# A change to a kernel

A Trainium2 kernel in Tile. Each change is traced through the code before it is run; then its result is given, and at the end why.

## The inputs

From the reference program:

~~~python
D_MODEL = 1024
BATCH = 1
SEQ = 2048
DEPTH = 1
HEAD_DIM = 64
MIX_WIDTH = D_MODEL
FOX_HEADS = (MIX_WIDTH // 2) // HEAD_DIM
SWA_Q_HEADS = (MIX_WIDTH // 2) // HEAD_DIM
SWA_KV_HEADS = 2
SWA_GROUP = SWA_Q_HEADS // SWA_KV_HEADS
WINDOW = 128
Q_BLOCK = 128
ROPE_THETA = 10000.0
RMS_EPS = 1e-6
FOX_W = FOX_HEADS * HEAD_DIM
SWA_W = SWA_Q_HEADS * HEAD_DIM
SWA_KV_W = SWA_KV_HEADS * HEAD_DIM
IN_SIZES = (FOX_W, FOX_W, FOX_W, FOX_HEADS, FOX_W, SWA_W, SWA_KV_W, SWA_KV_W, SWA_W)
IN_WIDTH = FOX_W * 4 + FOX_HEADS + SWA_W * 2 + SWA_KV_W * 2
kernel_name = "hybrid_fox_swa_sink_parallel_heads"
_drawn_inputs = setup_inputs
def setup_inputs(seed: int = 0) -> dict:
    key = jax.random.key(seed)
    ks = jax.random.split(key, 12)
    x = jax.random.normal(ks[0], (BATCH, SEQ, D_MODEL), jnp.float32)
    c = jax.random.normal(ks[1], (BATCH, D_MODEL), jnp.float32)
    positions = jnp.broadcast_to(jnp.arange(SEQ, dtype=jnp.int32)[None, :], (BATCH, SEQ))
    w_ada = jax.random.normal(ks[2], (DEPTH, D_MODEL, 3 * D_MODEL), jnp.float32) * (0.5 * D_MODEL ** -0.5)
    b_ada = jax.random.normal(ks[3], (DEPTH, 3 * D_MODEL), jnp.float32) * 0.02
    g_pre = 1.0 + 0.1 * jax.random.normal(ks[4], (DEPTH, D_MODEL), jnp.float32)
    w_in = jax.random.normal(ks[5], (DEPTH, D_MODEL, IN_WIDTH), jnp.float32) * D_MODEL ** -0.5
    b_fgate = jax.random.uniform(ks[6], (DEPTH, FOX_HEADS), jnp.float32, 1.0, 4.0)
    sinks = jax.random.normal(ks[7], (DEPTH, SWA_Q_HEADS), jnp.float32)
    w_out = jax.random.normal(ks[8], (DEPTH, MIX_WIDTH, D_MODEL), jnp.float32) * MIX_WIDTH ** -0.5
    g_post = 1.0 + 0.1 * jax.random.normal(ks[9], (DEPTH, D_MODEL), jnp.float32)
    return {"x": x, "c": c, "positions": positions, "w_ada": w_ada, "b_ada": b_ada,
            "g_pre": g_pre, "w_in": w_in, "b_fgate": b_fgate, "sinks": sinks,
            "w_out": w_out, "g_post": g_post}
def setup_inputs(seed=0):
    import zlib
    import numpy as np
    out = dict(_drawn_inputs(seed))
    spreads = {}
    factors = {'sinks': 8.0}
    for name, (base, spread) in spreads.items():
        noise = np.random.default_rng([zlib.crc32(name.encode()), seed]).standard_normal(out[name].shape)
        drawn = base * np.exp(spread * noise) if base else spread * noise
        out[name] = __import__('jax').numpy.asarray(drawn.astype(out[name].dtype))
    for name, factor in factors.items():
        out[name] = (out[name] * factor).astype(out[name].dtype)
    return out
~~~

## The kernel

This version passes the check below. Parts that the changes do not touch are left out, as marked.

~~~python
import math
from contextlib import ExitStack
import concourse.bass as bass
import concourse.tile as tile
from concourse import mybir
from concourse.bass_isa import ReduceOp
from concourse.masks import make_identity
from concourse._compat import with_exitstack
F32 = mybir.dt.float32
F16 = mybir.dt.float16
BF16 = mybir.dt.bfloat16
I32 = mybir.dt.int32
# ... lines 13 to 15 left out
P = 128
S = 2048
D = 1024
KT = D // P
NB = S // P
CH = 512
NCH = S // CH
# ... lines 23 to 26 left out
VB = P + 8
# ... lines 28 to 35 left out
def hybrid_layer(
    ctx: ExitStack,
# ... lines 38 to 51 left out
):
    nc = tc.nc
    V, A, G, PE, SP = nc.vector, nc.scalar, nc.gpsimd, nc.tensor, nc.sync
    xs, os_ = x[0], out[0]
    w_ada0, w_in0, w_out0 = w_ada[0], w_in[0], w_out[0]
    DRAM = bass.MemoryType.DRAM
    PSUM = bass.MemoryType.PSUM
    dram = ctx.enter_context(tc.tile_pool(name="dram", bufs=1, space=DRAM))
    bkx = ExitStack()
    ps_bk = bkx.enter_context(tc.tile_pool(name="ps_bk", bufs=1, space=PSUM, reuse_waits="tile"))
    psx = ExitStack()
    ps_x = psx.enter_context(tc.tile_pool(name="ps_x", bufs=5, space=PSUM, reuse_waits="tile"))
    const = ctx.enter_context(tc.tile_pool(name="const", bufs=1))
    small = ctx.enter_context(tc.tile_pool(name="small", bufs=4))
    o_d = [dram.tile([CH, D], F32, name=f"o_d{t}") for t in range(NCH)]
    z_d = dram.tile([KT, P, S], F32, name="z_d")
# ... lines 68 to 74 left out
    def rsqrt_mean(dst, ss, n):
        v = sm(n, "rs_v")
        V.tensor_scalar(v[:], ss, 1.0 / D, EPS, op0=ALU.mult, op1=ALU.add)
        y = sm(n, "rs_y")
        h = small.tile([P, n], I32, tag="rs_h", name="rs_h")
        V.tensor_scalar(h[:], v[:].bitcast(I32), 1, None, op0=ALU.logical_shift_right)
        V.tensor_scalar(y[:].bitcast(I32), h[:], -1, 0x5F3759DF, op0=ALU.mult, op1=ALU.add)
        V.tensor_scalar(v[:], v[:], -0.5, None, op0=ALU.mult)
        for it in range(3):
            t = sm(n, "rs_t")
            if n == 1:
                V.scalar_tensor_tensor(t[:], y[:], y[:], v[:], op0=ALU.mult, op1=ALU.mult)
            else:
                V.tensor_tensor(t[:], y[:], y[:], op=ALU.mult)
                V.tensor_tensor(t[:], t[:], v[:], op=ALU.mult)
            y2 = dst if it == 2 else sm(n, "rs_y")
            V.scalar_tensor_tensor(y2[:], t[:], 1.5, y[:], op0=ALU.add, op1=ALU.mult)
            y = y2
    def root_scale(dst, ss):
        h = small.tile([P, 1], I32, tag="rs_h", name="sc_h")
# ... lines 95 to 100 stand in the diff
    wpq = right.enter_context(tc.tile_pool(name="wpq", bufs=1, side="right"))
    mxp = right.enter_context(tc.tile_pool(name="mxp", bufs=3, side="right"))
    early = ExitStack()
    def early_pool(name, bufs):
        return early.enter_context(tc.tile_pool(name=name, bufs=bufs, side="right", reuse_waits="tile"))
    xin, hst, vbw = early_pool("xin", 4), early_pool("hst", 3), early_pool("vbw", 1)
# ... lines 107 to 113 stand in the diff
    wmx = const.tile([P, 32], F32, name="wmx")
    wmt = [const.tile([P, 32], F32, name=f"wmt{n}") for n in range(2)]
    V.memset(wmx[:], 0.0)
    Gp = const.tile([P, KT], F32, name="Gp")
    Shp = const.tile([P, KT], F32, name="Shp")
    ident = const.tile([P, P], F32, name="ident")
    identh = const.tile([P, P], F16, name="identh")
    lift = const.tile([P, 1], F32, name="lift")
    pfl = const.tile([P, 1], F32, name="pfl")
    csum = const.tile([P, 8, NB], F32, name="csum")
    dmask = const.tile([P, P], BF16, name="dmask")
    triu = const.tile([P, P], F32, name="triu")
    ones = const.tile([P, P], F32, name="ones")
    sil = const.tile([P, KT], F32, name="sil")
    kf = const.tile([P, 1], F32, name="kf")
    mxs = const.tile([P, 4], F32, name="mxs")
    bmask = const.tile([P, 2 * P], F32, name="bmask")
# ... lines 131 to 134 left out
    wsc = const.tile([P, KT], F32, name="wsc")
# ... lines 136 to 141 left out
    held, order_ = set(), [0, 1, 2]
# ... lines 143 to 155 left out
    def after(n, f):
        late.append([n, f])
# ... lines 158 to 165 left out
    def w_load(key, pieces, eng=None):
        width = VB if key == "vb" else P
        raw = (vbw if key == "vb" else wpool).tile([P, KT, width], F32, tag="wraw", name=f"wr_{key}")
        o = 0
        for col0, n in pieces:
            (eng or G).dma_start(raw[:, :, o:o + n], w_in0[:, col0:col0 + n].rearrange("(k p) n -> p k n", p=P))
            o += n
        wq[key] = [raw]
    def w_max(key):
# ... lines 175 to 178 left out
        def put():
            G.dma_start(md[:].rearrange("(b j) o -> b (j o)", b=4),
                    mt[:].rearrange("(b r) j -> b r j", b=4)[:, 0, :])
            wq[key].append(md)
        if lag[0]:
            after(lag[0], put)
        else:
            put()
    def w_back(key):
        mxr = mxp.tile([P, P], F32, tag="mxr", name="mxr")
        G.dma_start(mxr[:], wq[key].pop().rearrange("p o -> (p o)").partition_broadcast(P))
        wq[key].append(mxr)
    def w_scale(key):
        floor = key[:2] == "qk"
        raw, mxr = wq[key]
        if key in first:
# ... lines 195 to 205 left out
        wq[key] = [raw, pw, sw]
    def w_high(key):
        raw, pw, sw = wq[key]
        width = VB if key == "vb" else P
        pool = vbw if key == "vb" else wpq if key[0] in "qk" else wpool
        whl = pool.tile([P, 2, KT, width], F16, tag="whl", name=f"wh_{key}")
        A.activation(whl[:, 0], raw[:], AF.Identity, scale=sw[:])
        wq[key].append(whl)
    def w_low(key, part, parts=2):
        raw, pw, sw, whl = wq[key]
        ks = slice(KT * part // parts, KT * (part + 1) // parts)
        V.scalar_tensor_tensor(whl[:, 1, ks], raw[:, ks], sw[:], whl[:, 0, ks], op0=ALU.mult, op1=ALU.subtract)
        if part == parts - 1:
# ... lines 219 to 225 left out
    scl, isc, czs, kaps = {}, {}, {}, {}
    def col(name):
        return const.tile([P, 1], F32, name=name)
    def w_done(key):
        kind, j = key[:2], key[2:]
        pw = pws[key]
        if kind == "qk":
# ... lines 233 to 243 left out
        else:
            czs[key] = col(f"cz_{key}")
            V.tensor_scalar(czs[key][:], pw[:], pH[:], 2.0 ** -29, op0=ALU.mult, op1=ALU.mult)
            n = int(j) + (4 if kind == "zb" else 0)
            V.tensor_tensor(fac8[:, n:n + 1], kaps["vb" if kind == "zb" else f"va{j}"][:], czs[key][:], op=ALU.mult)
    def pieces(key):
# ... lines 250 to 252 left out
        if kind == "qk":
            return [(OFF_QA + j * 64, 64), (OFF_KA + j * 64, 64)]
        return [({"qb": OFF_QB, "kb": OFF_KB, "va": OFF_VA, "za": OFF_ZA, "zb": OFF_ZB}[kind] + j * P, P)]
    def proj_units(key, ci, evac):
        st_ = {}
        def unit(k):
            if k == 0:
                st_[0] = bank(True)
            whl, ps = wq[key], bk[st_[0]][:]
            for n, (a, b) in enumerate(((0, 0), (0, 1), (1, 0))):
                PE.matmul(ps, whl[:, a, k, :], hT[ci][:, b, k, :],
                          start=(k == 0 and n == 0), stop=(k == KT - 1 and n == 2))
            if k == KT - 1:
                evac(ps, lambda: release(st_[0]))
        return [lambda k=k: unit(k) for k in range(KT)]
    def value_units(key, ci, dst):
        st_ = {}
        def unit(n_):
            if n_ == 0:
                st_[0] = bank(True)
            whl, ps = wq[key], bk[st_[0]][:]
            u = n_ // 2
            for k in range(4 * (n_ % 2), 4 * (n_ % 2) + 4):
                for n, (a, b) in enumerate(((0, 0), (1, 0), (0, 1))):
                    PE.matmul(ps[:, u * P:(u + 1) * P], hT[ci][:, a, k, u * P:(u + 1) * P], whl[:, b, k, :],
                              start=(k == 0 and n == 0), stop=(k == KT - 1 and n == 2))
            if n_ == 7:
                hi, lo = dst()
                pv4 = ps.rearrange("p (t h d) -> p t h d", t=4, h=2)
                after(1, lambda: A.activation(hi, pv4, AF.Copy, scale=PS_SCALE))
                def low():
                    for h in range(2):
                        V.scalar_tensor_tensor(lo[:, :, h], pv4[:, :, h], PS_SCALE, hi[:, :, h],
                                               op0=ALU.mult, op1=ALU.subtract)
                    release(st_[0])
                after(2, low)
# ... lines 289 to 308 stand in the diff
        else:
            xt[t] = (xlate["pool"] if t >= 12 else xin).tile([P, D], F32, tag="xt", name=f"xt{t}")[:]
        SP.dma_start(xt[t], xs[t * P:(t + 1) * P, :])
    def squares(ci, us=range(4)):
        if ci not in rstd:
            rstd[ci] = sm(4, "ss"), sm(4, "rst")
        for u in us:
            junk = hst.tile([P, D], BF16, tag="junk", name="junk", bufs=1)
            A.activation(junk[:], xt[ci * 4 + u], AF.Square, accum_out=rstd[ci][0][:, u:u + 1])
    def root(ci):
        ss, rst = rstd[ci]
        rsqrt_mean(rst, ss[:], 4)
    def normal(ci, us=range(4)):
        for u in us:
            t, r = ci * 4 + u, rstd[ci][1][:, u:u + 1]
            if ci == 0 or (ci == 1 and u % 2):
                A.activation(xt[t], xt[t], AF.Copy, scale=r)
            else:
                V.tensor_scalar(xt[t], xt[t], r, None, op0=ALU.mult)
    def turn(ci, k):
        px = ps_x.tile([P, CH], F32, tag="x", name="px")
        for u in range(4):
            PE.transpose(px[:, u * P:(u + 1) * P], xt[ci * 4 + u][:, k * P:(k + 1) * P], ident[:])
        hf = hst.tile([P, CH], F32, tag="hf", name="hf")
        hi, lo = hT[ci][:, 0, k, :], hT[ci][:, 1, k, :]
        high = k % 2 == 0 if ci else k in (0, 4)
        def scaled():
            for dst in ([hi] if high else []) + [hf[:]]:
                A.activation(dst, px[:], AF.Identity, scale=Gp[:, k:k + 1], bias=Shp[:, k:k + 1])
        def split():
            if not high:
                V.tensor_copy(hi, hf[:])
            V.tensor_tensor(lo, hf[:], hi, op=ALU.subtract)
        return scaled, split
    def turn_x(ci, k):
        scaled, split = turn(ci, k)
        after(1, scaled)
        after(2, split)
    def spread(g):
        gr, gc = slice(32 * g, 32 * g + 32), slice(g * CH, (g + 1) * CH)
        for r in range(4):
            rr = slice(32 * r, 32 * r + 32)
            SP.dma_start(cosT[rr, gc], cs_[gr, :])
            SP.dma_start(sinT[rr, gc], (sp_ if r % 2 else sn_)[gr, :])
    start = ExitStack()
    st = start.enter_context(tc.tile_pool(name="start", bufs=1, reuse_waits="tile"))
    wad = start.enter_context(tc.tile_pool(name="wad", bufs=8, reuse_waits="tile"))
    with tc.manual_schedule():
        rows = st.tile([P, P], F32, name="rows")
        posi = st.tile([P, CH], I32, name="posi")
        ifr = st.tile([P, 1], F32, name="ifr")
        A.dma_start(ifr[:], inv_freq)
        for g in range(4):
            A.dma_start(posi[32 * g:32 * g + 32, :], positions[0, g * CH:(g + 1) * CH].partition_broadcast(32))
# ... lines 363 to 365 left out
        SP.dma_start(rows[0:8], c[0].rearrange("(k p) -> k p", p=P))
        SP.dma_start(rows[8:16], g_pre[0].rearrange("(k p) -> k p", p=P))
        SP.dma_start(rows[16:40], b_ada[0].rearrange("(k p) -> k p", p=P))
        wa = {}
        def load_ada(half, k):
            wa[half, k] = wad.tile([P, D], F32, tag="wa", name=f"wa{half}{k}")
            SP.dma_start(wa[half, k][:], w_ada0[k * P:(k + 1) * P, half * D:(half + 1) * D])
# ... lines 373 to 375 left out
        for key in first[:2]:
            w_load(key, pieces(key))
        G.dma_start(snk[:], sinks[0].partition_broadcast(P))
        G.dma_start(bfg[:], b_fgate[0].partition_broadcast(P))
        V.tensor_copy(identh[:], ident[:])
        PE.transpose(bk[0][:, :P], rows[:], ident[:])
        cols = st.tile([P, 40], F32, name="cols")
        V.tensor_copy(cols[:], bk[0][:, :40])
        th = st.tile([P, KT], F32, name="th")
        A.activation(th[:], cols[:, 0:8], AF.Tanh, scale=0.5)
        hc = st.tile([P, KT], F32, name="hc")
        V.tensor_scalar(hc[:], cols[:, 0:8], 0.5, None, op0=ALU.mult)
        V.scalar_tensor_tensor(sil[:], th[:], 1.0, hc[:], op0=ALU.add, op1=ALU.mult)
        silb = st.tile([P, KT, 32], F32, name="silb")
        V.tensor_copy(silb[:], sil[:].unsqueeze(2).broadcast_to([P, KT, 32]))
        sel = st.tile([P, P], F32, name="sel")
# ... lines 392 to 395 left out
        arow = [st.tile([P, D], F32, name=f"arow{n}") for n in range(2)]
# ... lines 397 to 402 left out
        def ada_row(half, n):
            A.activation(arow[half][:, n * CH:(n + 1) * CH], pm[half][n][:], AF.Copy)
# ... lines 405 to 412 left out
        zero = st.tile([P, 2 * P], F32, name="zero")
        V.memset(zero[:], 0.0)
        bm1 = st.tile([P, 2 * P], F32, name="bm1")
        G.affine_select(bm1[:], zero[:], [[-1, 2 * P]], ALU.is_ge, NEG, base=P, channel_multiplier=1)
        G.affine_select(bmask[:], bm1[:], [[1, 2 * P]], ALU.is_ge, NEG, base=-1, channel_multiplier=-1)
        dm32 = st.tile([P, P], F32, name="dm32")
        G.affine_select(dm32[:], zero[:, :P], [[-1, P]], ALU.is_ge, NEG, base=0, channel_multiplier=1)
        G.affine_select(triu[:], ones[:], [[1, P]], ALU.is_ge, 0.0, base=0, channel_multiplier=-1)
        ang = st.tile([P, CH], F32, name="ang")
        kh = st.tile([P, CH], F32, name="kh")
        kl = st.tile([P, CH], F32, name="kl")
# ... lines 424 to 430 left out
        V.tensor_tensor(kl[:], kl[:], kh[:], op=ALU.subtract)
        rest, parts = TWO_PI, []
        for _ in range(3):
            e = math.floor(math.log2(rest))
            q = 2.0 ** (e - 11)
            part = math.floor(rest / q) * q
            parts.append(part)
            rest -= part
        for part in parts:
            for kk in (kh, kl):
                V.scalar_tensor_tensor(ang[:], kk[:], -part, ang[:], op0=ALU.mult, op1=ALU.add)
# ... lines 442 to 446 left out
        A.activation(sp_[:], ang[:], AF.Sin)
        V.scalar_tensor_tensor(kh[:], ang[:], -1.0, ang[:], op0=ALU.mult, op1=ALU.max)
        V.tensor_scalar(kh[:], kh[:], -1.0, math.pi / 2, op0=ALU.mult, op1=ALU.add)
        A.activation(cs_[:], kh[:], AF.Sin)
        A.activation(sn_[:], sp_[:], AF.Copy, scale=-1.0)
        A.activation(dmask[:], dm32[:], AF.Copy)
        def col8(name):
            return st.tile([P, KT], F32, name=name)
# ... lines 455 to 458 left out
        w_load("zb0", pieces("zb0"), SP)
        for t in range(4, 8):
            load_x(t)
        w_load("zb1", pieces("zb1"), SP)
        for k in range(0, KT, 2):
            ada_two(1, k)
        mx3 = st.tile([P, 3], F32, name="mx3")
        for n, key in enumerate(first[:2]):
            V.tensor_reduce(mx3[:, n:n + 1], wq[key][0][:], axis=AX.XY, op=ALU.max, apply_absolute_value=True)
        def over_all(cols_, dst, name):
            n = cols_.shape[1]
            PE.transpose(bk[0][0:n, 0:P], cols_, ident[:])
            m = st.tile([n, 1], F32, name=f"m{name}")
            V.tensor_reduce(m[:], bk[0][0:n, 0:P], axis=AX.X, op=ALU.max)
            d = st.tile([n, n], F32, name=f"d{name}")
# ... lines 474 to 477 left out
        for n, key in enumerate(first[:2]):
# ... lines 479 to 494 left out
        pre = st.tile([P, 1], F32, name="pre")
# ... lines 496 to 505 left out
        rm = st.tile([P, 2], F32, name="rm")
# ... lines 507 to 509 left out
        rmx = st.tile([P, 1], F32, name="rmx")
# ... lines 511 to 518 left out
        bm = st.tile([P, 1], F32, name="bm")
# ... lines 520 to 522 left out
        ipH = st.tile([P, 1], F32, name="ipH")
# ... lines 524 to 542 left out
        for key in ("kb", "vb"):
# ... lines 544 to 547 left out
    def open_fox():
# ... lines 549 to 552 left out
        fxv = right.enter_context(tc.tile_pool(name="fxv", bufs=1, side="right", reuse_waits="tile"))
        vt = fx["vt"] = fxv.tile([P, NB, 8, VW], F16, name="vt")
        fx["lk"] = fxv.tile([P, 3, NB], F16, name="lk")
        fx["lq"] = [fxv.tile([P, 2, 4], F16, name=f"lq{n}") for n in range(2)]
        fx["cst"] = cst = fxv.tile([P, 2, XR], F16, name="cst")
# ... lines 558 to 565 left out
    def swa_pool(name, bufs, **kw):
        return swa.enter_context(tc.tile_pool(name=name, bufs=bufs, reuse_waits="tile", **kw))
    op_ = swa_pool("op", 3)
    onp = swa_pool("onp", 2)
    stp = swa_pool("stp", 2)
# ... lines 571 to 574 left out
    xlate["pool"] = xlx.enter_context(tc.tile_pool(name="xlate", bufs=4, reuse_waits="tile"))
    fl = fap.tile([P, NB, 8], F32, name="fl")
    kst = [kvp.tile([P, 2, S], F16, name=f"kst{g}") for g in range(2)]
    vb = kvp.tile([P, NB, 2, P], F16, name="vb")
    turn_lag = [0]
    def evac_rope(ci, finish, pool):
        cols_ = slice(ci * CH, (ci + 1) * CH)
        def evac(ps, free):
            qf = swt.tile([P, CH], F32, tag="qf", name="qf")
            qs = swt.tile([P, CH], F32, tag="qs", name="qs")
            qc = op_.tile([P, CH], F32, tag="tz", name="qc")
            stg = (pool or abp).tile([P, 2, CH], F16, tag="st", name="stb")
            def copy():
                A.activation(qf[:], ps, AF.Copy, scale=PS_SCALE)
                for r in range(4):
                    SP.dma_start(qs[32 * r:32 * r + 32, :], qf[32 * (r ^ 1):32 * (r ^ 1) + 32, :])
            def cos():
                V.scalar_tensor_tensor(qc[:], ps, PS_SCALE, cosT[:, cols_], op0=ALU.mult, op1=ALU.mult)
                free()
            def low():
                V.tensor_tensor(stg[:, 1, :], qc[:], stg[:, 0, :], op=ALU.subtract)
                finish(stg)
            after(1, copy)
            after(2, cos)
            d = turn_lag[0]
            after(5 + d, lambda: G.tensor_tensor(qs[:], qs[:], sinT[:, cols_], op=ALU.mult))
            after(6 + d, lambda: V.tensor_tensor(qc[:], qc[:], qs[:], op=ALU.add))
            after(7 + d, lambda: A.activation(stg[:, 0, :], qc[:], AF.Copy))
            after(8 + d, low)
        return evac
    def kb_units(ci):
        cols_ = slice(ci * CH, (ci + 1) * CH)
        def finish(stg):
            for g in range(2):
                for h in range(2):
                    SP.dma_start(kst[g][64 * h:64 * h + 64, :, cols_], stg[64 * g:64 * g + 64, :, :])
        return proj_units("kb", ci, evac_rope(ci, finish, stp))
    def vb_units(ci):
        st_ = {}
        def unit(n_):
# ... lines 615 to 618 left out
            ps = bk[st_[u // 2]][:, o:o + VB]
            for k in range(4 * (n_ % 2), 4 * (n_ % 2) + 4):
                for n, (a, b) in enumerate(((0, 0), (1, 0), (0, 1))):
                    PE.matmul(ps, hT[ci][:, a, k, u * P:(u + 1) * P], whl[:, b, k, :],
                              start=(k == 0 and n == 0), stop=(k == KT - 1 and n == 2))
            if n_ % 4 == 3:
                t0, n = 4 * ci + 2 * (u // 2), st_[u // 2]
                ps2 = bk[n][:, 0:2 * VB].rearrange("p (t c) -> p t c", t=2)
                def high():
                    for h in range(2):
                        A.activation(vb[:, t0:t0 + 2, h, 0:64], ps2[:, :, 64 * h:64 * h + 64], AF.Copy, scale=PS_SCALE)
                def low():
                    for h in range(2):
                        V.scalar_tensor_tensor(vb[:, t0:t0 + 2, h, 64:128], ps2[:, :, 64 * h:64 * h + 64], PS_SCALE,
                                               vb[:, t0:t0 + 2, h, 0:64], op0=ALU.mult, op1=ALU.subtract)
# ... lines 634 to 636 left out
                after(1, high)
                after(2, low)
        return [lambda n=n: unit(n) for n in range(8)]
    def gates():
# ... lines 641 to 644 left out
        def logs():
            A.activation(na, na, AF.Exp)
            A.activation(na, na, AF.Ln, bias=1.0)
# ... lines 648 to 670 left out
        after(1, logs)
        after(3, total)
        after(4, sums)
# ... lines 674 to 678 left out
    class Pair:
# ... lines 680 to 694 left out
        def maxima(self):
            key = f"qb{self.j}"
            snk2 = snk[:, 2 * self.j:2 * self.j + 2]
            self.sm_ = sws.tile([P, 2, 2, 2 * P + 1], F32, tag="ss", name="sm_")
            m = sm(4, "b_m")
            self.nb = sm(4, "b_nb")
            for e, (i, k0, nk) in enumerate(self.blocks):
                w = nk * P
                G.tensor_copy(self.sm_[:, e, :, w:w + 1], snk2.unsqueeze(2))
                for h in range(2):
                    V.tensor_tensor_reduce(self.sm_[:, e, h, :w], self.pss[:, h, e * 2 * P:e * 2 * P + w],
                                           bmask[:, 2 * P - w:], scale=scl[key][:], scalar=snk2[:, h:h + 1],
                                           op0=ALU.add, op1=ALU.max, accum_out=m[:, 2 * e + h:2 * e + h + 1])
                V.tensor_scalar(self.nb[:, 2 * e:2 * e + 2], m[:, 2 * e:2 * e + 2], -1.0, LIFT,
                                op0=ALU.mult, op1=ALU.add)
        def exps(self):
            self.rs = sm(4, "b_rs")
            for e, (i, k0, nk) in enumerate(self.blocks):
                for h in range(2):
                    p, c = self.sm_[:, e, h, :nk * P + 1], slice(2 * e + h, 2 * e + h + 1)
                    A.activation(p, p, AF.Exp, bias=self.nb[:, c], accum_out=self.rs[:, c])
        def split(self):
            n = self.nt * P
            m = 8 * self.j + self.i // 2
            part = [ring[(2 * m + a) % 3] for a in range(2)]
            self.ptt = ptp.tile([P, 2, 8, P], F16, tag="pt", name="ptb")
# ... lines 721 to 724 left out
            cuts = [(p, [t[:, at * P:at * P + k * p.shape[2]].rearrange("p (k c) -> p k c", k=k) for t in part])
                    for p, at, k in cuts]
            def high():
                for p, (hi, lo) in cuts:
                    A.activation(hi, p, AF.Copy)
                SP.dma_start_transpose(self.ptt[:, 0, 0:self.nt, :], part[0][:, 0:n])
            def low():
                for p, (hi, lo) in cuts:
                    V.tensor_tensor(lo, p, hi, op=ALU.subtract)
                SP.dma_start_transpose(self.ptt[:, 1, 0:self.nt, :], part[1][:, 0:n])
                self.rinv = sm(4, "b_ri")
                V.reciprocal(self.rinv[:], self.rs[:])
            after(1, high)
            after(2, low)
        def pv(self):
# ... lines 740 to 748 left out
            def out_():
                on = onp.tile([P, 2, P], F32, tag="on", name="on")
                V.tensor_tensor(on[:].rearrange("p e (h d) -> p (e h) d", h=2), po[:],
                                self.rinv[:].unsqueeze(2).broadcast_to([P, 4, 64]), op=ALU.mult)
                G.dma_start(o_d[i // 4][(i % 4) * P:(i % 4 + 2) * P, (4 + j) * P:(5 + j) * P]
                            .rearrange("(e p) c -> p e c", p=P), on[:])
            after(1, out_)
    pkeys, punits = [], []
    def add(key, us):
        if key not in pkeys and key not in ("kb", "vb"):
            at = len(punits) - (24 if key[:2] == "za" else 0)
            leads = (46, 36, 26, 15, 11, 8, 7, 5) if key[:2] in ("va", "zb") else (46, 36, 26, 14, 9, 6, 4, 3)
            fs = (lambda: w_load(key, pieces(key)), lambda: w_max(key), lambda: w_back(key), lambda: w_scale(key),
                  lambda: w_high(key), lambda: w_low(key, 0), lambda: w_low(key, 1), lambda: w_done(key))
            for n, f in enumerate(fs):
                if key == "zb0":
                    if n >= 3:
                        events.setdefault(n + 9, []).append(f)
                elif key == "zb1":
                    if n >= 3:
                        events.setdefault((18, 20, 22, 24, 25)[n - 3], []).append(f)
                else:
                    events.setdefault(max(at - leads[n], n), []).append(f)
        if key not in pkeys:
            pkeys.append(key)
        punits.extend(us)
    events = {}
    others = []
    for kind, j in (("zb", 0), ("zb", 1), ("va", 0), ("zb", 2), ("zb", 3), ("va", 1), ("va", 2)):
        key = f"{kind}{j}"
        others += [(key, va_units(j, ci) if kind == "va" else proj_units(key, ci, evac_z(4 + j, key, ci)))
                   for ci in range(NCH)]
# ... lines 781 to 797 left out
    for ci in range(NCH):
        n0 = len(punits)
        add("kb", kb_units(ci))
        add("vb", vb_units(ci))
        if ci < 3:
            add(*others[ci])
            add(*others[NCH + ci])
            mine, punits[n0:] = punits[n0:], []
            at_ = [14, 16, 18, 20, 22, 24, 26, 28] if ci else [17, 19, 21, 23, 25, 27, 29, 31]
            for n, u in enumerate(mine):
                punits.append(u)
                if n in at_:
                    punits.append(lambda ci=ci, k=at_.index(n): turn_x(ci + 1, k))
# ... lines 811 to 818 left out
    n0 = len(punits)
# ... lines 820 to 822 left out
    add(*others[NCH - 1])
    add("qb0", qb_units(0, 1))
    add(*others[2 * NCH - 1])
    N_PRO = len(punits)
    qbs = [(f"qb{c_ // 4}", qb_units(c_ // 4, c_ % 4)) for c_ in range(2, 16)]
    n_o = 2 * NCH
    for n, (key, us) in enumerate(qbs):
        add(key, us)
        lim = 2 * NCH + n + 1 if n + 1 < len(qbs) else len(others)
# ... lines 832 to 834 left out
    N_SWA = len(punits)
    for ci in range(2):
        add("va3", va_units(3, ci))
    def evac_qk(hd, ci):
        cols_ = slice(ci * CH, (ci + 1) * CH)
        def evac(ps, free):
            T = Ts[hd % 2]
            stg = stp.tile([P, 2, CH], F16, tag="st", name="stq")
            def lo():
                V.scalar_tensor_tensor(stg[:, 1, :], ps, PS_SCALE, stg[:, 0, :], op0=ALU.mult, op1=ALU.subtract)
                free()
                for n in range(2):
                    SP.dma_start(T[0:64, n, cols_], stg[0:64, 0, :])
                SP.dma_start(T[64:128, 3, cols_], stg[64:128, 0, :])
                SP.dma_start(T[0:64, 2:4, cols_], stg[64:128, :, :])
                SP.dma_start(T[64:128, 1, cols_], stg[0:64, 1, :])
            after(1, lambda: A.activation(stg[:, 0, :], ps, AF.Copy, scale=PS_SCALE))
            after(2, lo)
        return evac
    def qk_units(hd, ci):
        return proj_units(f"qk{hd}", ci, evac_qk(hd, ci))
    def za_units(hd, n):
        j, ci = hd // 2, 2 * (hd % 2) + n
        return proj_units(f"za{j}", ci, evac_z(j, f"za{j}", ci))
    for ci in range(NCH):
        add("qk0", qk_units(0, ci))
    N_QK0 = len(punits)
    for ci in range(2, NCH):
        add("va3", va_units(3, ci))
# ... lines 864 to 873 stand in the diff
        for _ in range(n):
            for f in events.pop(pos[0], []):
                f()
            punits[pos[0]]()
            pos[0] += 1
            if each:
                each()
    cnt = [0]
    def tick2():
        cnt[0] += 1
        if cnt[0] % 2 == 0:
            tick()
    swa_order = tc.manual_schedule()
    with swa_order:
        fill(N_PRO - 2, tick2)
        psx.close()
# ... lines 890 to 894 left out
        ring = [(stp if n < 2 else spp).tile([P, 2, CH], F16, tag="st", name=f"sp{n}")[:]
# ... lines 896 to 904 left out
        for n, wd in enumerate(windows):
            goal = base + (N_SWA - base) * (n + 1) // NW
            todo = goal - pos[0]
            part = [todo * (m + 1) // 4 - todo * m // 4 for m in range(4)]
# ... lines 909 to 911 left out
            fill(part[0])
            tick()
            fill(part[1])
# ... lines 915 to 920 left out
            fill(part[2])
            tick()
            fill(part[3])
# ... lines 924 to 938 left out
    def fox_pool(name, bufs, **kw):
        return fox.enter_context(tc.tile_pool(name=name, bufs=bufs, reuse_waits="tile", **kw))
# ... lines 941 to 945 left out
    foxl, foxo = ExitStack(), ExitStack()
    op_ = foxl.enter_context(tc.tile_pool(name="opa", bufs=2, reuse_waits="tile"))
    stp = foxl.enter_context(tc.tile_pool(name="stpa", bufs=3, reuse_waits="tile"))
    fxq = fox_pool("fxq", 1, side="right")
    gat = fox_pool("gat", 1, side="right")
# ... lines 951 to 954 left out
    def w_square(m):
        if m:
            t = wsq.pop(m - 1)[:]
            A.activation(t, t, AF.Square, accum_out=wss[:, m - 1:m])
        if m < 32:
            wsq[m] = wsp.tile([P, 2 * P], F32, tag="wsq", name="wsq")
            SP.dma_start(wsq[m][:], w_out0[m // 4 * P:(m // 4 + 1) * P, m % 4 * 2 * P:(m % 4 + 1) * 2 * P])
# ... lines 962 to 967 left out
    cmask = gat.tile([P, CH], BF16, name="cmask")
    fxs = ExitStack()
    fxp = fxs.enter_context(tc.tile_pool(name="fxp", bufs=3, side="right", reuse_waits="tile"))
    fxh = fxs.enter_context(tc.tile_pool(name="fxh", bufs=3, side="right", reuse_waits="tile"))
    gacc = gat.tile([P, D], F32, name="gacc")
    gw = {}
    def gate_load(k):
        gw[k] = gat.tile([P, D], F32, tag="gw", name=f"gw{k}")
        src = {KT: b_ada[0, 2 * D:3 * D].partition_broadcast(P), KT + 1: g_post[0].partition_broadcast(P)}
        G.dma_start(gw[k][:], src[k] if k in src else w_ada0[k * P:(k + 1) * P, 2 * D:3 * D])
    def gate_use(k):
        if k == 0:
            V.tensor_scalar(gacc[:], gw[k][:], sil[:, 0:1], None, op0=ALU.mult)
        elif k < KT:
            V.scalar_tensor_tensor(gacc[:], gw[k][:], sil[:, k:k + 1], gacc[:], op0=ALU.mult, op1=ALU.add)
        elif k == KT:
            for n in range(2):
                cc = slice(n * CH, (n + 1) * CH)
                pg = bk[bank()][:]
                PE.matmul(pg, ones[:], gacc[:, cc], start=True, stop=True)
                V.tensor_tensor(gw[k][:, cc], pg, gw[k][:, cc], op=ALU.add)
            V.tensor_copy(gacc[:], gw[k][:])
        else:
            V.tensor_tensor(gacc[:], gacc[:], gw[k][:], op=ALU.mult)
    def const_rows(n, slot):
        px = bk[bank()][:]
        PE.matmul(px[0:XR, 0:P], fx["cst"][:, slot // 2, :], identh[:], start=True, stop=True)
        for c_ in range(NCH):
            after(1, lambda c_=c_: A.activation(
                Ts[n][64:XR, slot, c_ * CH:(c_ + 1) * CH].rearrange("p (u q) -> p u q", u=4),
                px[64:XR, 0:P].unsqueeze(1).broadcast_to([XR - 64, 4, P]), AF.Copy))
    def ext_rows(cols, w, places):
        px = bk[bank()][:]
        PE.matmul(px[0:w, 0:P], cols, identh[:], start=True, stop=True)
        rw = fxr.tile([48, P], F16, tag="rw", name="rw")
        def put():
            A.activation(rw[0:w, :], px[0:w, 0:P], AF.Copy)
            for c0, n, dst in places:
                SP.dma_start(dst, rw[c0:c0 + n, :])
        after(1, put)
    vt, lk, lq = fx["vt"], fx["lk"], fx["lq"]
    Ts = [fxq.tile([P, 4, S], F16, name=f"T{n}") for n in range(2)]
    def key_limbs(hd):
        cv = sm(NB, "a_cv")
        V.tensor_scalar(cv[:], csum[:, hd, :], isc[f"qk{hd}"][:], None, op0=ALU.mult)
# ... lines 1013 to 1023 left out
    def max_units(hd, ci):
        T = Ts[hd % 2]
        def seg(u, pc):
# ... lines 1027 to 1036 left out
            else:
                V.tensor_tensor_reduce(mx[:, :w], mx[:, :w], cmask[:, CH - w:], scale=1.0, scalar=2 * NEG,
                                       op0=ALU.add, op1=ALU.max, accum_out=m3[:, u, pc:pc + 1])
# ... lines 1040 to 1058 left out
    class Step:
# ... lines 1060 to 1067 left out
        def scores(self):
            T, ci = Ts[self.hd % 2], self.ci
            self.st = ps_st.tile([P, 2 * CH], F32, tag="st", name="sta")
            for b, u0, o in self.blocks:
# ... lines 1072 to 1075 left out
                PE.matmul(self.st[:, o:o + w], T[:, 3, kb_], T[:, 1, qc], start=True, stop=False)
                PE.matmul(self.st[:, o:o + w], T[0:XR, 2, kb_], T[0:XR, 0, qc], start=False, stop=True)
        def exp32(self):
            self.p32 = fxp.tile([P, 2 * CH], F32, tag="p32", name="p32")
            A.activation(self.p32[:, :self.w], self.st[:, :self.w], AF.Exp, scale=scl[f"qk{self.hd}"][:], bias=lift[:])
            if self.blocks[0][0] >= 4 * self.ci:
                n = self.blocks[1][2]
                pd = self.p32[:, :2 * n].rearrange("p (b q) -> p b q", b=2)[:, :, :P]
                G.affine_select(pd, pd, [[0, 2], [1, P]], ALU.is_ge, 0.0, base=0, channel_multiplier=-1)
        def high(self):
            self.ph = fxh.tile([P, 2, 2 * CH], F16, tag="ph", name="pha")
            A.activation(self.ph[:, 0, :self.w], self.p32[:, :self.w], AF.Copy)
        def low(self):
            V.tensor_tensor(self.ph[:, 1, :self.w], self.p32[:, :self.w], self.ph[:, 0, :self.w], op=ALU.subtract)
        def pv(self):
# ... lines 1091 to 1102 left out
            if self.last:
                rinv = sm(4, "a_ri")
                V.reciprocal(rinv[:], po[:, :, 64])
                on = op_.tile([P, 4, 64], F32, tag="ona", name="ona")
                V.tensor_tensor(on[:], po[:, :, 0:64], rinv[:].unsqueeze(2).broadcast_to([P, 4, 64]), op=ALU.mult)
                SP.dma_start(o_d[self.ci][:, hd * 64:(hd + 1) * 64].rearrange("(u p) d -> p u d", p=P), on[:])
        po_ = {}
    steps = []
    for hd in range(8):
        for ci in range(NCH):
            bl = [[b, b + 1] for b in range(0, 4 * ci + 4, 2)]
            steps += [Step(hd, ci, b, n == 0, n == len(bl) - 1) for n, b in enumerate(bl)]
    NS = len(steps) // 8
    munits, ext = [], None
    for hd in range(8):
        for ci in range(NCH):
            us, ext2 = max_units(hd, ci)
# ... lines 1120 to 1126 stand in the diff
        nonlocal op_, stp
        foxl.close()
# ... lines 1129 to 1138 stand in the diff
        V.reciprocal(fm[:], fm[:])
        V.tensor_tensor(ysc[:], wrt[:], fm[:], op=ALU.mult)
        V.tensor_scalar(wsc[:], fac8[:], ysc[:], None, op0=ALU.mult)
    w_raw = {}
    def w_out_load(m):
        k, cc = m % KT, slice((m // KT) * CH, (m // KT + 1) * CH)
        w_raw[m] = stp.tile([P, CH], F32, tag="st", name=f"wo{m}")
        SP.dma_start(w_raw[m][:], w_out0[k * P:(k + 1) * P, cc])
    def w_out_split(m):
        k, cc = m % KT, slice((m // KT) * CH, (m // KT + 1) * CH)
# ... lines 1149 to 1155 stand in the diff
        def load(self):
            t = self.t
            rows_ = slice(t * P, (t + 1) * P)
            self.o = Ts[0][:, t % 2, :].bitcast(F32)
            SP.dma_start(self.o, o_d[t // 4][(t % 4) * P:(t % 4 + 1) * P, :])
            self.z = Ts[0][:, 2 + t % 2, :].bitcast(F32).rearrange("p (k n) -> p k n", k=KT)
            SP.dma_start(self.z, z_d[:, :, rows_].rearrange("k p n -> p k n"))
        def turn(self, lag):
            px = [bk[bank()][:].rearrange("p (k n) -> p k n", k=4) for _ in range(2)]
            for k in range(KT):
                PE.transpose(px[k // 4][:, k % 4, :], self.o[:, k * P:(k + 1) * P], ident[:])
            self.hl = wpool.tile([P, 2, KT, P], F16, tag=("whl", "wraw")[self.t % 2], name="oz")
            self.sc = sm(1, "w_pw")
            hi, lo = self.hl[:, 0], self.hl[:, 1]
            gs = sm(1, "w_mx")
            def gate():
                for h in range(2):
                    z = self.z[:, 4 * h:4 * h + 4, :]
                    V.tensor_tensor(z, px[h], z, op=ALU.mult)
            def squares_():
                junk = stp.tile([P, KT, P], BF16, tag="st", name="zj")
                A.activation(junk[:], self.z, AF.Square, accum_out=gs[:])
            def scale_():
                pg = bk[bank()][:, 0:1]
                PE.matmul(pg, ones[:], gs[:], start=True, stop=True)
                root_scale(self.sc[:], pg)
            after(1, gate)
            after(2, squares_)
            after(lag, scale_)
            after(lag + 1, lambda: A.activation(hi, self.z, AF.Copy, scale=self.sc[:]))
            after(lag + 2, lambda: V.scalar_tensor_tensor(lo, self.z, self.sc[:], hi, op0=ALU.mult, op1=ALU.subtract))
        def product(self, n, k):
            cc = slice(n * CH, (n + 1) * CH)
            if k == 0:
                self.b = bank(True)
                if n == 0:
                    self.ss = sm(2, "y_ss")
                else:
                    self.x = oio["x"]()
                    SP.dma_start(self.x[:], xs[self.t * P:(self.t + 1) * P, :])
            py, b = bk[self.b][:], self.b
            for m_, (i, j) in enumerate(((0, 0), (0, 1), (1, 0))):
                PE.matmul(py, self.hl[:, i, k, :], w_slot(8 * j + k)[:, cc],
                          start=(k == 0 and m_ == 0), stop=(k == KT - 1 and m_ == 2))
            if k < KT - 1:
                return
            def evac():
                if n == 0:
                    self.y = oio["y"]()
                junk = stp.tile([P, 2, CH], BF16, tag="st", name="yj")
                A.activation(junk[:, 0, :], py, AF.Square, accum_out=self.ss[:, n:n + 1])
                V.tensor_tensor(self.y[:, cc], py, gacc[:, cc], op=ALU.mult)
                release(b)
            after(1, evac)
            if n == 1:
                last = self.t == NB - 1
                after(2 if last else 4, self.root)
                after(2 if last else 7, self.store)
        def root(self):
            ss = self.ss
            inv = sm(1, "w_sw")
            V.tensor_tensor(inv[:], self.sc[:], ysc[:], op=ALU.mult)
            V.reciprocal(inv[:], inv[:])
            V.tensor_tensor(ss[:, 0:1], ss[:, 0:1], ss[:, 1:2], op=ALU.add)
            V.tensor_scalar(ss[:, 0:1], ss[:, 0:1], inv[:], inv[:], op0=ALU.mult, op1=ALU.mult)
            rst = sm(1, "y_rs")
            rsqrt_mean(rst, ss[:, 0:1], 1)
            V.tensor_tensor(rst[:], rst[:], inv[:], op=ALU.mult)
            self.rst = rst
        def store(self):
            y, rst = self.y, self.rst
            parts = 2 if self.t == NB - 1 else 1
            for n in range(parts):
                cc = slice(n * D // parts, (n + 1) * D // parts)
                V.scalar_tensor_tensor(y[:, cc], y[:, cc], rst[:], self.x[:, cc], op0=ALU.mult, op1=ALU.add)
                SP.dma_start(os_[self.t * P:(self.t + 1) * P, cc], y[:, cc])
# ... lines 1232 to 1245 left out
            if opos[0] in oloads:
                outs[oloads[opos[0]]].load()
            ounits[opos[0]]()
            opos[0] += 1
            if each:
                each()
    with tc.manual_schedule():
        mi = 0
        V.memset(cmask[:], 0.0)
        V.tensor_copy(cmask[:, 3 * P:], dmask[:])
        for n in range(2):
            for slot in (2, 0):
                const_rows(n, slot)
                tick()
        fill(8, tick2)
        key_limbs(0)
# ... lines 1262 to 1268 stand in the diff
                mi += 1
            tick2()
# ... lines 1271 to 1277 stand in the diff
        w_acc = 0
        lag[0] = 4
# ... lines 1280 to 1287 stand in the diff
            todo = []
            nmn = m_goal - mi
            a = b = 0
            while a < npn or b < nmn:
                if b >= nmn or (a < npn and a * nmn <= b * npn):
                    todo.append(lambda: fil(1))
                    a += 1
                else:
                    todo.append(munits[mi + b])
# ... lines 1297 to 1303 stand in the diff
                    w_out_load(m)
            stp_.exp32()
            tick()
            if s:
                steps[s - 1].low()
            if hd == 7:
                for m in w_at.get(r, []):
                    w_out_split(m)
            for u in todo[:half]:
                u()
            stp_.high()
            if s + 1 < len(steps):
                steps[s + 1].scores()
            tick()
            if s >= PV_LAG:
# ... lines 1319 to 1325 stand in the diff
            if hd == 7 and r == 0:
                for m in w_at[2] + w_at[3]:
                    w_out_load(m)
            if hd == 7 and r in (4, 6):
                outs[r // 2 - 2].load()
            if hd == 7 and r in (6, 8):
                outs[r // 2 - 3].turn(4)
            if s % 4 == 1 and s // 4 <= 32:
                w_square(s // 4)
            if s == 136:
                w_root()
            if s % 8 == 2 and s // 8 < KT + 2:
                gate_load(s // 8)
            if s % 8 == 7 and s // 8 < KT + 2:
                gate_use(s // 8)
        assert pos[0] == len(punits) and mi == len(munits) and opos[0] == N_IN and not events
        tick()
        steps[-1].low()
        for n in range(PV_LAG, 0, -1):
# ... lines 1345 to 1351 left out
    foxo.close()
# ... lines 1353 to 1356 left out
_OUTS = [((1, S, D), "float32")]
# ... lines 1358 to 1379 left out
~~~

## The check

Each version is built for the chip and then run in the instruction-level simulator with its race detector on. The run must end, and the outputs must be finite and agree with the reference within bounds. A version can fail by a data race, a semaphore race, a deadlock, NaN or inf, wrong values, a read of memory that it has not written, or a refusal by the build. The simulator fills memory that was never written with NaN and refuses most reads of bytes that still belong to an earlier tile. Tile gives a tile its slot at its first write; tiles of one tag take their slots in the order in which the code first writes them, while other ready work may be reordered; a deadlock over slots is found when the kernel is built.

## Change 1, to the kernel above

~~~diff
--- before.py
+++ after.py
@@ -95,6 +95,7 @@
         V.tensor_scalar(h[:], ss.bitcast(I32), 1, None, op0=ALU.logical_shift_right)
         V.tensor_scalar(dst.bitcast(I32), h[:], -1, 0x5F3759DF + (15 << 23), op0=ALU.mult, op1=ALU.add)
     right = ExitStack()
+    hpb = ctx.enter_context(tc.tile_pool(name="hpb", bufs=1))
     hpx = ExitStack()
     hpool = hpx.enter_context(tc.tile_pool(name="hpool", bufs=1))
     wpool = right.enter_context(tc.tile_pool(name="wpool", bufs=2, side="right"))
@@ -107,7 +108,7 @@
     trig = early_pool("trig", 1)
     swx = ExitStack()
     swc = swx.enter_context(tc.tile_pool(name="swc", bufs=1))
-    hT = [hpool.tile([P, 2, KT, CH], F16, name=f"hT{i}") for i in range(NCH)]
+    hT = [(hpool if i < 2 else hpb).tile([P, 2, KT, CH], F16, name=f"hT{i}") for i in range(NCH)]
     cosT = swc.tile([P, S], F32, name="cosT")
     sinT = swc.tile([P, S], F32, name="sinT")
     pH = const.tile([P, 1], F32, name="pH")
@@ -289,20 +290,20 @@
         return [lambda n=n: unit(n) for n in range(8)]
     def evac_z(kt, key, ci):
         def evac(ps, free):
-            t = op_.tile([P, CH], F32, tag="tz", name="tz")
+            t = oio["z"][ci % 2] if "w" in oio else op_.tile([P, CH], F32, tag="tz", name="tz")[:]
             def mul():
-                V.scalar_tensor_tensor(t[:], t[:], 1.0, ps, op0=ALU.add, op1=ALU.mult)
+                V.scalar_tensor_tensor(t, t, 1.0, ps, op0=ALU.add, op1=ALU.mult)
                 free()
                 if lag[0]:
                     after(lag[0], store)
                 else:
                     store()
             def store():
-                G.dma_start(z_d[kt, :, ci * CH:(ci + 1) * CH], t[:])
-            after(1, lambda: A.activation(t[:], ps, AF.Tanh, scale=czs[key][:]))
+                G.dma_start(z_d[kt, :, ci * CH:(ci + 1) * CH], t)
+            after(1, lambda: A.activation(t, ps, AF.Tanh, scale=czs[key][:]))
             after(2, mul)
         return evac
-    xt, rstd, xlate = {}, {}, {}
+    xt, rstd, xlate, oio = {}, {}, {}, {}
     def load_x(t):
         if t // 4 == 1:
             xt[t] = hT[3][:, (t % 4) // 2, 4 * (t % 2):4 * (t % 2) + 4, :].rearrange("p k n -> p (k n)").bitcast(F32)
@@ -864,10 +865,10 @@
     N_V3 = len(punits)
     for hd in range(1, 9):
         for part in range(6):
-            if part in (3, 5):
-                add(f"za{(hd - 1) // 2}", za_units(hd - 1, (part - 3) // 2))
+            if part > 3:
+                add(f"za{(hd - 1) // 2}", za_units(hd - 1, part - 4))
             elif hd < 8:
-                add(f"qk{hd}", qk_units(hd, (0, 1, 2, 0, 3)[part]))
+                add(f"qk{hd}", qk_units(hd, part))
     windows = [Pair(j, i) for j in range(4) for i in range(0, NB, 2)]
     pos = [0]
     def fill(n, each=None):
@@ -1120,7 +1121,7 @@
             munits += us[:2] + ([ext] if ext else []) + us[2:]
             ext = ext2
     munits += [lambda: None, lambda: None, ext]
-    M_HEAD, M_LEAD, PV_LAG = 44, 26, 2
+    M_HEAD, M_LEAD, PV_LAG, P_LEAD, P_LAST = 44, 36, 2, 16, 16
     def w_slot(n):
         return oio["w"][:, n // KT, n % KT, :]
     def open_out():
@@ -1129,10 +1130,19 @@
         hpx.close()
         wo = foxo.enter_context(tc.tile_pool(name="wo", bufs=1, reuse_waits="tile"))
         op_ = foxo.enter_context(tc.tile_pool(name="opo", bufs=2, reuse_waits="tile"))
-        stp = foxo.enter_context(tc.tile_pool(name="stpo", bufs=6, reuse_waits="tile"))
-        oxy = foxo.enter_context(tc.tile_pool(name="oxy", bufs=2, reuse_waits="tile"))
-        oio["x"] = lambda: oxy.tile([P, D], F32, tag="xr", name="xr")
-        oio["y"] = lambda: oxy.tile([P, D], F32, tag="yg", name="yg")
+        stp = foxo.enter_context(tc.tile_pool(name="stpo", bufs=5, reuse_waits="tile"))
+        oxy = [hT[2][:, a, 4 * b:4 * b + 4, :].rearrange("p k n -> p (k n)").bitcast(F32)
+               for a in range(2) for b in range(2)]
+        def rotate(key, views):
+            n = [0]
+            def next_():
+                n[0] += 1
+                return views[n[0] % 2]
+            oio[key] = next_
+        gz = gat.tile([P, D], F32, tag="gw", name="gz")
+        oio["z"] = [gz[:, n * CH:(n + 1) * CH] for n in range(2)]
+        rotate("x", oxy[:2])
+        rotate("y", oxy[2:])
         oio["w"] = wo.tile([P, 2, KT, D], F16, name="wohl")
         fm = sm(1, "w_p2")
         V.tensor_reduce(fm[:], fac8[:], axis=AX.X, op=ALU.max)
@@ -1149,7 +1159,6 @@
         raw, hi = w_raw.pop(m), w_slot(k)[:, cc]
         A.activation(hi, raw[:], AF.Copy, scale=wsc[:, k:k + 1])
         V.scalar_tensor_tensor(w_slot(8 + k)[:, cc], raw[:], wsc[:, k:k + 1], hi, op0=ALU.mult, op1=ALU.subtract)
-    oio = {}
     class Out:
         def __init__(self, t):
             self.t = t
@@ -1262,7 +1271,7 @@
         key_rows(0)
         tick()
         while pos[0] < N_V3 or mi < M_LEAD:
-            if pos[0] < N_V3:
+            if pos[0] < N_V3 + P_LEAD:
                 fill(1)
             if mi < M_LEAD and pos[0] >= N_QK0 - 10:
                 munits[mi]()
@@ -1271,7 +1280,7 @@
         for _ in range(3):
             tick()
         steps[0].scores()
-        p0, p_tot = pos[0], len(punits) - pos[0]
+        p0, p_tot = N_V3, len(punits) - N_V3
         w_at = {2: [0], 3: [1], 4: [2], 5: [3], 6: [4], 8: [5], 10: [6], 11: [7], 12: [8], 13: [9], 14: [10],
                 15: [11, 12], 16: [13, 14], 17: [15]}
         w_all = sum(s.w for s in steps[:7 * NS])
@@ -1280,8 +1289,10 @@
         for s, stp_ in enumerate(steps):
             hd, r = divmod(s, NS)
             w_acc += stp_.w
-            npn = p0 + min(p_tot, 14 + p_tot * w_acc // w_all) - pos[0]
+            npn = p0 + P_LEAD + (p_tot - P_LEAD - P_LAST) * w_acc // w_all - pos[0]
             fil = fill
+            if hd == 7 and r < 8:
+                npn = len(punits) - P_LAST + P_LAST * (r + 1) // 8 - pos[0]
             if hd == 7 and r >= 8:
                 npn, fil = N_IN * max(r - 9, 0) // (NS - 10) - opos[0], ofill
             m_goal = min(len(munits), M_LEAD + int(round((s + 1) * M_HEAD / NS)))
@@ -1297,7 +1308,7 @@
                     b += 1
             mi = m_goal
             half = (len(todo) + 1) // 2
-            if r == 2 and hd + 1 < 8:
+            if r == 1 and hd + 1 < 8:
                 key_limbs(hd + 1)
             if hd == 7 and r:
                 for m in w_at.get(r + 3, []):
@@ -1319,7 +1330,7 @@
                 steps[s - PV_LAG].pv()
             for u in todo[half:]:
                 u()
-            if r == 3 and hd + 1 < 8:
+            if r == 2 and hd + 1 < 8:
                 key_rows(hd + 1)
             if hd == 7 and r == 0:
                 open_out()
~~~

### Trace

1. Hunks in order.
 - `hpb` is a new left pool below `hpool`; `hT[2]` and `hT[3]` move into it.
 - `evac_z` takes `oio["z"][ci % 2]` once `"w" in oio`, otherwise an `op_` tile of tag `tz`. `oio` is created earlier.
 - The per-head unit order becomes four `qk` parts, then two `za` parts.
 - `M_LEAD` goes from 26 to 36; `P_LEAD` and `P_LAST` are 16.
 - `open_out`: `stpo` has 5 buffers, x and y become views of `hT[2]`, and `gz` takes tag `gw`.
 - The late `oio = {}` is removed.
 - The pacing of `npn` changes; `key_limbs` and `key_rows` run one step earlier.

2. Views of `hT[2]`. Each slice is 4 x 512 F16 = 4096 bytes, or 1024 F32, so the shape is right. Could x or y overwrite projection inputs? The last 16 units are `za_units(7, 0)` and `za_units(7, 1)`: j = 3, ci = 2 and 3. At `hd == 7`, `npn` adds two units per step for r = 0 to 7. `hT[2]` is last read at r = 3, while output units start with `max(r - 9, 0)`, nonzero from r = 10. That closes it. DMA and VectorE write SBUF, which is legal.

3. `gz`. `gate_load` runs for s // 8 < 10, so the last `gate_use` is at s = 79. `open_out` is at s = 140. The first writer of `gz` is the Tanh activation of ci = 2, evacuated at r = 3. The halves serve ci = 2 and ci = 3 once each. This closes.

4. Space around `open_out`. `hpool` now holds 2 x 16 KiB = 32 KiB, and `wo` is 2 x 8 x 1024 x 2 bytes = 32 KiB. The old `opa` has `tz` 2 x 2 KiB plus `ona` 2 x 1 KiB = 6 KiB, and `stpa` 3 x 2 KiB = 6 KiB. The new `opo` holds only `ona`, 2 KiB, and `stpo` 5 x 2 KiB = 10 KiB. Both pairs come to 12 KiB. The sizes fit, and on these figures the new pools reuse the bytes of `opa` and `stpa`. Left-out lines could place a pool in between.

5. Unit pacing. `p_tot` = 7 x 48 + 16 = 352, so 320 units spread over 140 steps. A diagonal pair has w = 2n - 128, so a head totals 17408 and `w_all` = 121856.
 - First trip, s = 0: 320 x 896 / 121856 = 2 units beyond the lead of 16.
 - s = 138: w_acc = 121856 - 384, giving 318.
 - s = 139: exactly 320, so `npn` = 2.
 The last of these 320 + 16 units is `za_units(6, 1)`, k = 7, which is `za3` with ci = 1. It runs in step 139, immediately before head 7.

6. Where in step 139? `m_goal` goes from 36 + 306 to 36 + 308, so `nmn` = 2. The merge gives unit, max, unit, max, and `half` = 2. The second unit is in `todo[half:]`, after both ticks of step 139.

7. That unit's `evac`. `"w"` is not yet in `oio`, so it takes an `op_` tile, in `opa`. `after(1, ...)` is the Tanh, at the first tick of s = 140. `after(2, mul)` runs at the second tick, and with `lag[0] = 4` it calls `after(lag[0], store)`. The store is due four ticks later, at s = 142. (The body of `tick` is left out; one count per tick is what the names show.)

8. Does `opa` live until then? At `hd == 7 and r == 0`, after the second tick, `open_out()` runs `foxl.close()`, which closes `opa`. Then `w_out_load(m)` for `w_at[2] + w_at[3]` takes two `stpo` tiles and issues their SP DMAs at s = 140. The store, `G.dma_start(z_d[kt, ...], t)`, is written two steps later and still reads the closed pool's tile. The new `"w" in oio` test protects only evacuations begun after `open_out`. Before the change, `min(p_tot, 14 + ...)` finished all units about 14 units, some five or six steps, before s = 140, so every store had been written by then. The margin is gone.

9. What follows? A tile's release depends on all its accessors, the late store included. Whichever new tile takes those bytes must wait for that release before its first write. By step 4, `stpo` slot 0 lies 2 KiB into the old `opa`; with either tag order it lies on a `tz` slot, and slot 1 lies on the other `tz` slot or on `ona`. `opo` takes the remainder. The whole section stands in `manual_schedule`, where the write at s = 140 (or the soon following `ona` write) precedes the store. The release then waits on an instruction behind the one waiting for the release. That is a cycle over slots. If the pool were instead freed at the close, the store would read another tile's bytes.

10. Does `qk` overwrite a `T` still in use? `qk2` ci = 0 ends at unit 56 past `N_V3`, when head 0 is about 0.875 done: ci = 3, blocks 10 and up. Columns 0 to 511 are no longer read by scores, so this closes.

11. Are the maxima ahead of `qk`? Segments number 4 + 8 + 12 + 16 = 40, plus 4 `ext` = 44 per head, so head 7 starts at index 307. At s = 123, `m_goal` = 309. `qk7` ci = 0 ends at s = 122 in the second half of `todo`, so `lo` with its DMAs into `T` comes at the second tick of s = 123, while index 307 stands in the first half. Its matmul lines are left out, but if it reads `T` directly it sees head 5's columns. That yields a stale maximum, a shift that normalisation largely cancels. It is a weaker suspicion.

12. `key_limbs` at r = 1 and `key_rows` at r = 2 come before index 307 at r = 3. The rows they write in head 7's `T` are shared with head 5, whose last scores are issued at s = 118. This holds.

13. Weighing. The lagged `z` store of `za3` ci = 1 out of the closed `opa` is fixed by program order. The stale maximum is mild. The forecast is a slot cycle found at build, with a read of another tile's data as the alternative form of the same fault. The left-out `tick` body and the close semantics are the remaining doubt.

Verdict before the run: it deadlocks (chance of passing: 35 in 100).

### Result

The version deadlocked.

~~~text
DeadlockException: Deadlock detected!
Tile yj_14694 (needed by I-14695, InstActivation from kernel.py::1215) is waiting for a slot of tag 'st' of pool 'stpo' (bufs=5); all of that tag's slots are held by wo11_14550, wo12_14552, wo13_14602, wo14_14604, wo15_14644.
If the tiles on a line above must be live at the same time, raise bufs= for their tag or give some of them another tag.
  line 1387, in kernel: with _tile.TileContext(nc) as tc:
~~~

## Trying a fix

The message puts ScalarE's Square into `yj` behind `wo11` to `wo15`, which hold all five `stpo` slots. `w_at` splits 11 and 12 at r = 15, 13 and 14 at r = 16, and 15 at r = 17, and each load comes three steps earlier. After the split of 10 at r = 14, and until the splits of r = 15, all five are loaded and unsplit. A `yj` evacuated there waits for Activations behind it on its own engine. Six buffers left one spare; `bufs=5` set this off. The repair must leave one slot free at every tick. A sixth buffer needs 2 KiB more than step 4's exactly filled 44 KiB. Spreading `w_at` over keys 2 to 17, one each, needs no space and delays no split.

~~~diff
--- before.py
+++ after.py
@@ -1282,6 +1282,6 @@
         steps[0].scores()
         p0, p_tot = N_V3, len(punits) - N_V3
-        w_at = {2: [0], 3: [1], 4: [2], 5: [3], 6: [4], 8: [5], 10: [6], 11: [7], 12: [8], 13: [9], 14: [10],
-                15: [11, 12], 16: [13, 14], 17: [15]}
+        w_at = {2: [0], 3: [1], 4: [2], 5: [3], 6: [4], 7: [5], 8: [6], 9: [7], 10: [8], 11: [9], 12: [10],
+                13: [11], 14: [12], 15: [13], 16: [14], 17: [15]}
         w_all = sum(s.w for s in steps[:7 * NS])
         w_acc = 0
~~~

At the first tick of a step only keys r to r + 3 are loaded and unsplit, at most four tiles; at the second tick at most three. One slot remains for `zj` or `yj`. No split moves later, so products still follow their weights. Pool sizes stay the same. The remaining risk is a fault hidden by this one: the lagged store out of `opa` from step 9, or the early maximum of step 11. A pass is more likely than not. Chance of passing: 72 in 100.

The patched version passed the check.

The run confirms that the spread `w_at` removes the deadlock, and that neither risk named in the forecast fails the check; the patched version was not run on a chip. That a `yj` falls in that window is shown by the message; the code alone does not show it, since `N_IN` is not printed. A slot free at every tick is enough but is not required: at the first ticks of r = 13 and r = 14 the passing kernel has six weight tiles loaded and unsplit on six buffers. The slot is needed at the ticks that write `zj` or `yj`. The patch cures the fault, with `bufs=5` kept. Splits 5 to 13 come one or two steps earlier, so their loads lose the gaps at r = 4 and 6, where `outs` loads.

## Why change 1 failed

A slot is held until its tile's last accessor; that is Tile's release rule. A split's VectorE half reads what its ScalarE half writes, so a weight tile cannot be released before its split on ScalarE. By its name, and by the deadlock itself, `manual_schedule` keeps ScalarE's order fixed, and the scratch tile stands ahead of that split. In the passing kernel a sixth slot protected the same lines.

On a chip. The build stops while the instructions are being ordered, so no program exists and nothing reaches a chip.

The trace in hindsight. The forecast was right, but by a wrong cause: the trace blamed the lagged `z` store out of `opa`, while the message names slots of `stpo`. The cut to 5 was read only as bytes in step 4; live tiles of `st` were never counted.

Step 9 is false: "The release then waits on an instruction behind the one waiting for the release". The patched version keeps the pacing and `foxl.close()` of steps 5 to 8 and builds, so that store makes no deadlock. The store is issued by GpSimd, while the loads at s = 140 are issued by SP and the `ona` write is VectorE's, so it does not stand behind them in its own engine's order.

Step 11's suspected stale maximum rests on unprinted matmul lines; if it is real, it also stands in the patched version, which keeps that pacing, so the check does not fail on it. The recounted numbers of steps 5, 6, 10 and 11 hold.

To carry over. When a change lowers `bufs` for a tag shared by prefetched tiles and scratch tiles under a fixed order, take each point where a scratch tile is first written, count the tiles of the tag that are already loaded and whose last use stands later in the order, add the scratch tile, and compare with `bufs`.
